# A change to a kernel

A Trainium2 kernel in raw Bass for eight cores. Each change is traced through the code before it is run; then its result is given, and at the end why.

## The inputs

From the reference program:

~~~python
D_MODEL = 1024
BATCH = 8
SEQ = 4096
DEPTH = 1
HEAD_DIM = 64
A_HEADS = D_MODEL // (2 * HEAD_DIM)
A_KV_HEADS = max(1, A_HEADS // 4)
A_WINDOW = 128
B_HEADS = D_MODEL // (2 * HEAD_DIM)
B_PATTERNS = ((128, 1), (512, 4), (2048, 16))
BLOCK = 128
ROPE_THETA = 10000.0
EPS = 1e-6
NEG = -1e30
A_WIDTH = A_HEADS * HEAD_DIM
A_KV_WIDTH = A_KV_HEADS * HEAD_DIM
B_WIDTH = B_HEADS * HEAD_DIM
MIX_WIDTH = A_WIDTH + B_WIDTH
IN_SPLITS = (A_WIDTH, A_KV_WIDTH, A_KV_WIDTH, A_WIDTH, B_WIDTH, B_WIDTH, B_WIDTH, B_WIDTH)
IN_WIDTH = sum(IN_SPLITS)
def setup_inputs(seed: int = 0) -> dict:
    key = jax.random.key(seed)
    ks = jax.random.split(key, 10)
    f32 = jnp.float32
    x = jax.random.normal(ks[0], (BATCH, SEQ, D_MODEL), f32)
    norm_gain = 1.0 + 0.1 * jax.random.normal(ks[1], (DEPTH, D_MODEL), f32)
    w_in = jax.random.normal(ks[2], (DEPTH, D_MODEL, IN_WIDTH), f32) * D_MODEL ** -0.5
    q_norm_a = 1.0 + 0.1 * jax.random.normal(ks[3], (DEPTH, HEAD_DIM), f32)
    k_norm_a = 1.0 + 0.1 * jax.random.normal(ks[4], (DEPTH, HEAD_DIM), f32)
    sinks_a = 0.5 * jax.random.normal(ks[5], (DEPTH, A_HEADS), f32)
    q_norm_b = 1.0 + 0.1 * jax.random.normal(ks[6], (DEPTH, HEAD_DIM), f32)
    k_norm_b = 1.0 + 0.1 * jax.random.normal(ks[7], (DEPTH, HEAD_DIM), f32)
    w_out = jax.random.normal(ks[8], (DEPTH, MIX_WIDTH, D_MODEL), f32) * MIX_WIDTH ** -0.5
    return {"x": x, "norm_gain": norm_gain, "w_in": w_in,
            "q_norm_a": q_norm_a, "k_norm_a": k_norm_a, "sinks_a": sinks_a,
            "q_norm_b": q_norm_b, "k_norm_b": k_norm_b, "w_out": w_out}
~~~

## The kernel

This version passes the check below. Parts that the changes do not touch are left out, as marked.

~~~python
import math
import numpy as np
import ml_dtypes
import concourse.bass as bass
import concourse.mybir as mybir
from collections import namedtuple
from contextlib import ExitStack
from concourse.bass_utils import run_bass_kernel_spmd
F32 = mybir.dt.float32
BF16 = mybir.dt.bfloat16
AF = mybir.ActivationFunctionType
ALU = mybir.AluOpType
S = 4096
D = 1024
E_IN = 3328
NCORES = 8
EPS = 1e-6
TB = 512
NTB = S // TB
NR, NA, NJJ = 4, 4, 32
C_QA, C_KA, C_VA, C_GA, C_QB, C_KB, C_VB, C_GB = 0, 512, 640, 768, 1280, 1792, 2304, 2816
QA, QB, KB = ([(_c + 128 * _i, _g, _k, _t + _i) for _i in range(4)]
              for _c, _g, _k, _t in ((C_QA, 0, "q", 0), (C_QB, 2, "q", 4), (C_KB, 3, "k", 1)))
QK = [(C_KA, 1, "k", 0), QA[0], QA[1], KB[0], QA[2], QA[3], KB[1], QB[0], QB[1], KB[2], QB[2], KB[3], QB[3]]
NQK = len(QK)
# ... lines 26 to 30 left out
def make_groups():
    groups = []
    add = lambda n, kind, *which: groups.extend((n, kind, i) for i in which)
    add(0, "qk", 0, 1, 2)
    add(1, "turn", 0, 1, 2, 3)
    add(1, "qk", 0, 1, 2)
    for pair in ((3, 6), (4, 5)):
        for n in range(2):
            add(n, "qk", *pair)
    for n in range(2):
        add(n, "gate", 0, 1)
    add(0, "qk", 7, 8)
    add(1, "qk", 7, 8)
    for n in range(2):
        add(n, "gate", 2, 3)
    for i in range(2):
        add(i, "va", 0)
        add(0, "vb", 2 * i)
        add(0, "qk", 9 + i)
        add(0, "vb", 2 * i + 1)
        add(1, "qk", 9 + i)
    for n in range(2):
        add(n, "gate", 4, 5)
    for i in range(2):
        add(1, "vb", 2 * i)
        add(0, "qk", 11 + i)
        add(1, "vb", 2 * i + 1)
        add(1, "qk", 11 + i)
    for n in range(2):
        add(n, "gate", 6, 7)
    for n in range(2, NTB):
        for i in range(NQK):
            add(n, "qk", i)
# ... lines 64 to 70 left out
GROUPS = make_groups()
NG = len(GROUPS)
of_kind = lambda kind: [(_n, _i) for _n, _kind, _i in GROUPS if _kind == kind]
CHUNKS, VTILES, GATES = of_kind("qk"), of_kind("vb"), of_kind("gate")
CHAIN, VTILE, GATED = ({_x: _k for _k, _x in enumerate(_list)} for _list in (CHUNKS, VTILES, GATES))
TURNED = {_i: _g for _g, (_n, _kind, _i) in enumerate(GROUPS) if _kind == "turn"}
GEND = [1 + max(_g for _g in range(NG) if GROUPS[_g][0] == _n) for _n in range(NTB)]
FIRST_CHUNK = [0, 0] + [_n * NQK for _n in range(2, NTB)]
LAST_GATES = [(0, 6)] + [(_n, 4) for _n in range(2, NTB)]
LAST_CHUNKS = [2 * NQK - 1] + [(_n + 1) * NQK - 1 for _n in range(2, NTB)]
def chunks_beside(lag, all_gates):
    beside, left = [], []
    for n, kind, i in GROUPS:
        now = []
        if kind == "qk":
            left.append(CHAIN[n, i])
            now = left[:-lag]
        elif kind == "gate" and (all_gates or (n, i) in LAST_GATES):
            now = left
        left = left[len(now):]
        beside.append(now)
    return beside
def build_nc():
    nc = bass.Bass("TRN2", target_bir_lowering=False)
    dt = lambda name, shape, dtype, kind: nc.dram_tensor(name, shape, dtype, kind=kind).ap()
    x = dt("x", [S, D], F32, "ExternalInput")
    w_in = dt("w_in", [D, E_IN], F32, "ExternalInput")
    w_out = dt("w_out", [D, D], F32, "ExternalInput")
    gain_b = dt("gain_b", [128, D], F32, "ExternalInput")
    gvec = dt("gvec", [128, 4], F32, "ExternalInput")
    sinks_rep = dt("sinks_rep", [128, 4], F32, "ExternalInput")
    cosT = dt("cosT", [128, S], F32, "ExternalInput")
# ... lines 103 to 109 stand in the diff
    KTs = dt("KTs", [5, 128, S], BF16, "Internal")
    GTs = dt("GTs", [8, 128, S], BF16, "Internal")
    VAs = dt("VAs", [S, 128], BF16, "Internal")
    VBs = dt("VBs", [S, 4, 128], BF16, "Internal")
    MTs = dt("MTs", [8, 128, S // 2], BF16, "Internal")
    with ExitStack() as ctx:
        sem = lambda n: ctx.enter_context(nc.semaphore(n))
        sems = lambda n, k: [sem(f"{n}{i}") for i in range(k)]
        sb = lambda n, s, d: ctx.enter_context(nc.sbuf_tensor(n, s, d))
        early = dict(Qc0=sb("Qc0", [128, S // NWIN], BF16), Kc0=sb("Kc0", [128, S], BF16),
                     Gc0=sb("Gc0", [128, S // NWIN], BF16), V1_0=sb("V1_0", [128, 17, 128], BF16),
                     mask_a=sb("mask_a", [128, 2, 512], BF16), ones_sb=sb("ones_sb", [128, 64], BF16),
                     sinkb=sb("sinkb", [128, 4], F32))
        with ExitStack() as c1:
            PB = projection_buffers(nc, c1)
        AB = attention_buffers(nc, ctx, early)
        OB = output_buffers(nc, ctx)
# ... lines 127 to 133 stand in the diff
        def tensor(e):
            P["tensor"](e)
            A["tensor"](e)
            O["tensor"](e)
        def scalar(e):
            P["scalar"](e)
            A["scalar"](e)
            O["scalar"](e)
        def vector(e):
            P["vector"](e)
            A["vector"](e)
            O["vector"](e)
        def gpsimd(e):
            P["gpsimd"](e)
            A["gpsimd"](e)
        def sync(e):
            P["sync"](e, lambda: A["sync"](e, True))
            A["sync"](e, False)
            O["sync"](e)
        with nc.Block() as block:
            block.tensor(tensor)
            block.scalar(scalar)
            block.vector(vector)
# ... lines 157 to 179 stand in the diff
        kp16=[sb(f"kp16_{i}", [128, TB], BF16) for i in range(NKP)],
# ... lines 181 to 200 stand in the diff
    s_tr, s_x0, s_x1v, s_x1s = sem("s_tr"), sem("s_x0"), sem("s_x1v"), sem("s_x1s")
    is_q = lambda k: QK[CHUNKS[k][1]][2] == "q"
    position = lambda n, i: CHAIN[n, i] - FIRST_CHUNK[n]
    qs_of_slot = lambda k: sum(is_q(x) for x in range(k % NSO, k + 1, NSO))
    ks_upto = lambda k: sum(not is_q(x) for x in range(k + 1))
    def wait_o16_free(e, k):
        if k >= NSO:
            if is_q(k - NSO):
                e.wait_ge(d_o16[k % NSO], 16 * qs_of_slot(k - NSO))
            else:
                e.wait_ge(s_kp, ks_upto(k - NSO))
    def wait_pj_free(e, g):
        if g < NPJ:
            return
        n, kind, i = GROUPS[g - NPJ]
        if kind == "qk":
            e.wait_ge(s_ta, CHAIN[n, i] + 1)
        elif kind == "vb":
            e.wait_ge(s_vb, VTILE[n, i] + 1)
        elif kind == "va":
            e.wait_ge(s_va, n + 1)
        elif kind == "turn":
# ... lines 223 to 228 stand in the diff
        if n == 0:
            e.wait_ge(s_x0, 4)
        elif n == 1:
            e.wait_ge(s_x1v, 2)
            e.wait_ge(s_x1s, 2)
        else:
            wait_turned(e, n)
    def wait_turned(e, n):
        e.wait_ge(d_xsT[n % NXB], 64 * len(range(n, 1, -NXB)))
    def load_x_tile(e, k):
        xv = T["x"].rearrange("(n j a r) d -> n r a j d", j=NJJ, a=NA, r=NR)
        for a in range(NA):
            e.dma_start(out=xt[k % NXT][32 * a:32 * a + 32, :], in_=xv[k // 4][k % 4][a]).then_inc(d_xt[k % NXT], 16)
    def stored(e, n):
        for s in range(NSO):
            e.wait_ge(d_o16[s], 16 * sum(is_q(k) for k in range(s, n * NQK, NSO)))
        for s in range(NKP):
            e.wait_ge(d_kp[s], 16 * len(range(s, ks_upto(n * NQK - 1), NKP)))
        for s in range(NSG):
            e.wait_ge(d_g16[s], 16 * len(range(s, n * 8, NSG)))
        for s in range(NVS):
            e.wait_ge(d_vst[s], 16 * len(range(s, n * 4, NVS)))
        for s in range(2):
            e.wait_ge(d_vast[s], 16 * len(range(s, n, 2)))
    def tensor(e):
        def project_fm(n, g, col):
            wait_pj_free(e, g)
            wait_xsT(e, n)
            if n == 0:
                e.wait_ge(d_w[wblock(col)], 16)
            for dc in range(8):
# ... lines 260 to 274 stand in the diff
                e.wait_ge(d_w[wblock(C_VB)], 16)
                e.wait_ge(d_w[wblock(C_VB + 256)], 16)
            for dc in range(8):
                i = e.matmul(pj(g)[:], lhsT=xsT[n % NXB][:, dc, j * 128:(j + 1) * 128], rhs=w16[:, dc, C_VB:C_VB + 512],
                             start=(dc == 0), stop=(dc == 7))
            i.then_inc(s_pj, 1)
        def project_va(n, g):
            wait_pj_free(e, g)
            for j in range(4):
                for dc in range(8):
                    i = e.matmul(pj(g)[:, 128 * j:128 * j + 128], lhsT=xsT[n % NXB][:, dc, j * 128:(j + 1) * 128],
                                 rhs=w16[:, dc, C_VA:C_VA + 128], start=(dc == 0), stop=(dc == 7))
            i.then_inc(s_pj, 1)
        def turn_x(g, j):
            wait_pj_free(e, g)
            e.wait_ge(s_xs16, 4 + j + 1)
            for c in range(8):
                i = e.transpose(out=tr_ps[g % NPJ][:, c, :], in_=xs16[j][:, c * 128:(c + 1) * 128], identity=ident_sb[:])
            i.then_inc(s_pj, 1)
        e.wait_ge(d_ident, 16)
        for j in range(4):
            e.wait_ge(s_xs16, j + 1)
            for c in range(8):
                i = e.transpose(out=tr_ps[j][:, c, :], in_=xs16[j][:, c * 128:(c + 1) * 128], identity=ident_sb[:])
            i.then_inc(s_tr, 1)
        for g, (n, kind, i) in enumerate(GROUPS):
            if kind == "qk":
                project_fm(n, g, QK[i][0])
            elif kind == "vb":
                project_vb(n, g, i)
            elif kind == "va":
                project_va(n, g)
            elif kind == "turn":
                turn_x(g, i)
# ... lines 309 to 315 stand in the diff
            if k >= 1:
                e.wait_ge(s_ss, k)
            e.activation(out=junk16[:], in_=xt[k % NXT][:], func=AF.Square, accum_out=ss[:, k:k + 1]).then_inc(s_ss, 1)
        def rms(k0, k1):
            e.wait_ge(s_ss, k1)
            e.activation(out=rstd[:, k0:k1], in_=ss[:, k0:k1], func=AF.Ln, scale=1.0 / D, bias=EPS).then_inc(s_ln, k1 - k0)
            e.wait_ge(s_ln, k1)
            e.activation(out=rstd[:, k0:k1], in_=rstd[:, k0:k1], func=AF.Exp, scale=-0.5).then_inc(s_rs, k1 - k0)
        def square_and_copy(n, g, i):
            k = CHAIN[n, i]
# ... lines 326 to 337 stand in the diff
        def inverse_norm(k):
            cs = k % NCH
            e.wait_ge(s_ms, k + 1)
            if k >= NCH:
                e.wait_ge(s_o16, k - NCH + 1)
            e.activation(out=rinv[cs][:], in_=ms_ps[k % 2][:], func=AF.Ln, bias=EPS).then_inc(s_lnv, 1)
            e.wait_ge(s_lnv, k + 1)
            e.activation(out=rinv[cs][:], in_=rinv[cs][:], func=AF.Exp, scale=-0.5,
                         bias=(-math.log(8.0) if is_q(k) else 0.0)).then_inc(s_rinv, 1)
        def gate(g, x):
            s = x % NSG
            e.wait_ge(s_pj, g + 1)
            if x >= NSG:
                e.wait_ge(d_g16[s], 16 * (x // NSG))
            e.activation(out=g16[s][:], in_=pj(g)[:], func=AF.Silu).then_inc(s_g16, 1)
        def store_gate(x):
            n, gi = GATES[x]
            e.wait_ge(s_g16, x + 1)
            e.dma_start(out=T["GTs"][gi][:, n * TB:(n + 1) * TB], in_=g16[x % NSG][:]).then_inc(d_g16[x % NSG], 16)
        def keep_turned(j):
            e.wait_ge(s_tr, j + 1)
            e.activation(out=xsT[0][:, :, j * 128:(j + 1) * 128], in_=tr_ps[j][:], func=AF.Copy).then_inc(s_x0, 1)
        def keep_second(g, j):
            e.wait_ge(s_pj, g + 1)
            e.activation(out=xsT[1][:, :, j * 128:(j + 1) * 128], in_=tr_ps[g % NPJ][:], func=AF.Copy).then_inc(s_x1s, 1)
        e.dma_start(out=ident_sb[:], in_=T["ident"]).then_inc(d_ident, 16)
        e.dma_start(out=gainb[:], in_=T["gain_b"]).then_inc(d_gain, 16)
# ... lines 365 to 371 left out
        beside = chunks_beside(2, True)
        for g, (n, kind, i) in enumerate(GROUPS):
            if kind == "qk" and i == 0 and 1 < n < NTB - 1:
                rms(4 * (n + 1), 4 * (n + 2))
            for k in beside[g]:
                inverse_norm(k)
            if kind == "qk":
# ... lines 379 to 389 left out
            elif kind == "gate":
# ... lines 391 to 396 left out
                elif 1 < n < NTB - 2 and i >= 4:
                    squares(4 * (n + 2) + i - 4)
        store_gate(len(GATES) - 1)
    def vector(e):
        def scale_x(k):
            e.wait_ge(s_rs, k + 1)
            if k >= 4:
                if k < 8:
                    e.wait_ge(s_tr, k - 3)
                elif k < 12:
                    e.wait_ge(s_pj, TURNED[k - 8] + 1)
# ... lines 408 to 411 left out
            e.scalar_tensor_tensor(out=xs16[k % 4][:], in0=xt[k % NXT][:], scalar=rstd[:, k:k + 1], in1=gainb[:],
                                   op0=ALU.mult, op1=ALU.mult).then_inc(s_xs16, 1)
        def rotate_cos(n, g, i):
            k = CHAIN[n, i]
            cs, gc = k % NCH, QK[i][1]
            e.wait_ge(s_qc, k + 1)
            if i == 0:
                e.wait_ge(d_cs[n % 2], 32 * (n // 2 + 1))
            if k >= NCH:
                e.wait_ge(s_tc, k - NCH + 1)
            e.scalar_tensor_tensor(out=ta[cs][:], in0=pj(g)[:], scalar=gv[:, gc:gc + 1], in1=cosb[n % 2][:],
# ... lines 423 to 432 stand in the diff
            if k >= NCH:
                e.wait_ge(s_o16, k - NCH + 1)
            e.tensor_tensor(out=tc[k % NCH][:], in0=ta[k % NCH][:], in1=tb[k % NCH][:], op=ALU.add).then_inc(s_tc, 1)
        def normalise(k):
# ... lines 437 to 439 left out
            e.tensor_tensor(out=o16[k % NSO][:], in0=tc[k % NCH][:], in1=rinv[k % NCH][:],
                            op=ALU.mult).then_inc(s_o16, 1)
        def copy_vb(n, g, j):
            k = VTILE[n, j]
            e.wait_ge(s_pj, g + 1)
            if k >= NVS:
                e.wait_ge(d_vst[k % NVS], 16 * (k // NVS))
            e.tensor_copy(out=vst[k % NVS][:], in_=pj(g)[:].rearrange("p (m e) -> p m e", m=4)).then_inc(s_vb, 1)
        def copy_va(n, g):
            e.wait_ge(s_pj, g + 1)
            if n >= 2:
                e.wait_ge(d_vast[n % 2], 16 * (n // 2))
            e.tensor_copy(out=vast[n % 2][:], in_=pj(g)[:].rearrange("p (j e) -> p j e", j=4)).then_inc(s_va, 1)
        def keep_turned(j):
            e.wait_ge(s_tr, j + 1)
            e.tensor_copy(out=xsT[0][:, :, j * 128:(j + 1) * 128], in_=tr_ps[j][:]).then_inc(s_x0, 1)
        def keep_second(g, j):
            e.wait_ge(s_pj, g + 1)
            e.tensor_copy(out=xsT[1][:, :, j * 128:(j + 1) * 128], in_=tr_ps[g % NPJ][:]).then_inc(s_x1v, 1)
        scale_x(0)
        scale_x(1)
        keep_turned(0)
# ... lines 462 to 468 stand in the diff
            elif kind == "va":
                copy_va(n, g)
            elif kind == "turn":
# ... lines 472 to 481 stand in the diff
                normalise(k)
            if kind == "qk":
                p = position(n, i)
                if n < 2 and 20 <= p < 24:
                    scale_x(8 + p - 20)
                elif 1 < n < NTB - 1 and i in (1, 3, 5, 7):
# ... lines 488 to 493 stand in the diff
            if x >= NKP:
                e.wait_ge(d_kp[x % NKP], 16 * (x // NKP))
            e.tensor_copy(out=kp16[x % NKP][:].rearrange("p (j a r) -> p r a j", a=NA, r=NR),
                          in_=o16[k % NSO][:].rearrange("p (r a j) -> p r a j", a=NA, r=NR)).then_inc(s_kp, 1)
        for b, c in enumerate(WCOLS):
            if b < 2:
                e.wait_ge(d_xt[b], 64)
            elif b == 2:
                e.wait_ge(d_xt[1], 128)
# ... lines 503 to 510 stand in the diff
        vav = T["VAs"].rearrange("(n j a r) e -> n a j r e", j=NJJ, a=NA, r=NR)
        def load_x(k):
            if k >= NXT:
                e.wait_ge(s_xs16, k - NXT + 1)
            load_x_tile(e, k)
        def load_tables(n):
            if n >= 2:
                e.wait_ge(s_tb, CHAIN[n - 2, NQK - 1] + 1)
            e.dma_start(out=cosb[n % 2][:], in_=T["cosT"][:, n * TB:(n + 1) * TB]).then_inc(d_cs[n % 2], 16)
            e.dma_start(out=sinb[n % 2][:], in_=T["sinT"][:, n * TB:(n + 1) * TB]).then_inc(d_cs[n % 2], 16)
        def store_qk(k):
            n, i = CHUNKS[k]
            cols = slice(n * TB, (n + 1) * TB)
            if is_q(k):
                e.wait_ge(s_o16, k + 1)
                e.dma_start(out=T["QTs"][QK[i][3]][:, cols], in_=o16[k % NSO][:]).then_inc(d_o16[k % NSO], 16)
            else:
                x = ks_upto(k) - 1
                e.wait_ge(s_kp, x + 1)
                e.dma_start(out=T["KTs"][QK[i][3]][:, cols], in_=kp16[x % NKP][:]).then_inc(d_kp[x % NKP], 16)
        def store_vb(n, j):
            k = VTILE[n, j]
            e.wait_ge(s_vb, k + 1)
            e.dma_start(out=vbv[n][j], in_=vst[k % NVS][:]).then_inc(d_vst[k % NVS], 16)
        def store_va(n):
            e.wait_ge(s_va, n + 1)
            e.dma_start(out=vav[n], in_=vast[n % 2][:]).then_inc(d_vast[n % 2], 16)
        def turn_x(k):
            n, j = k // 4, k % 4
            e.wait_ge(s_xs16, k + 1)
            if n >= NXB and j == 0:
                e.wait_ge(s_pj, GEND[n - NXB])
# ... lines 543 to 556 stand in the diff
            for k in beside[g]:
                store_qk(k)
            if kind == "qk":
                p = position(n, i)
                if n < 2 and 12 <= p < 16:
# ... lines 562 to 567 left out
                if 1 < n < NTB - 1 and i in (3, 5, 7, 9):
                    turn_x(4 * (n + 1) + (i - 3) // 2)
                    if n + 2 < NTB:
                        load_x(4 * (n + 2) + (i - 3) // 2)
            elif kind == "vb":
                store_vb(n, i)
            elif kind == "va":
                store_va(n)
            elif kind == "gate" and i == 4 and n == NTB - 2:
                load_first_pair()
    return dict(tensor=tensor, scalar=scalar, vector=vector, gpsimd=gpsimd, sync=sync, stored=stored,
                s_pj=s_pj, s_g16=s_g16, s_lnv=s_lnv, s_tb=s_tb, s_va=s_va)
M_A1, M_B1, M_B4, M_B4F, M_B16, M_B16F = range(6)
NMASK = 6
LAG, NP = 3, 6
NWIN, NU = 2, 16
Job = namedtuple("Job", "u w c dil n r half mask col0 group first last")
Group = namedtuple("Group", "u w c kind n r last fin")
def make_jobs():
    jobs, groups = [], []
    for u in range(NU):
# ... lines 589 to 599 left out
        for kind, n, r, work in plans:
            for i, (dil, jn, jr, half, mask, col0) in enumerate(work):
                jobs.append(Job(u, w, c, dil, jn, jr, half, mask, col0, len(groups), i == 0, i == len(work) - 1))
            fin = sum(g.kind == "tok" for g in groups)
# ... lines 604 to 608 left out
NFIN = sum(g.kind == "tok" for g in GROUPS_OUT)
UEND = [1 + max(k for k, j in enumerate(JOBS) if j.u == u) for u in range(NU)]
FEND = [4 * (u + 1) for u in range(NU)]
KLOAD = [6 * (u // 8) + (u % 8 // 2 if u % 8 < 4 else u % 8 - 2) for u in range(NU)]
# ... lines 613 to 615 left out
NMX = 4
def attention_buffers(nc, ctx, E):
    sb = lambda n, s, d: ctx.enter_context(nc.sbuf_tensor(n, s, d))
    W = S // NWIN
    B = dict(E)
    B["Pb"] = [sb(f"Pb{i}", [128, 2, 512], BF16) for i in range(NP)]
    B["tot"] = [sb(f"tot{i}", [128, 2, TB], F32) for i in range(2)]
    B["Rt"] = [sb(f"Rt{i}", [128, TB], F32) for i in range(2)]
    B["M1"] = [sb(f"M1_{i}", [128, TB], F32) for i in range(2)]
    B["Mx"] = [sb(f"Mx{i}", [128, TB], BF16) for i in range(NMX)]
    B["Qc"] = [E["Qc0"], sb("Qc1", [128, W], BF16)]
    B["Kc"] = [E["Kc0"], sb("Kc1", [128, S], BF16)]
    B["Gc"] = [E["Gc0"], sb("Gc1", [128, W], BF16)]
    B["V1"] = [E["V1_0"], sb("V1_1", [128, 17, 128], BF16)]
    B["V4"] = [sb(f"V4_{i}", [128, 4, 5, 128], BF16) for i in range(2)]
    B["V16"] = [sb(f"V16_{i}", [128, 16, 2, 128], BF16) for i in range(2)]
    B["mask_b"] = sb("mask_b", [128, NMASK - 1, 2, 512], BF16)
    B["acc"] = sb("acc", [128, 2, W], F32)
    B["mixw"] = sb("mixw", [128, 8, W], BF16)
    B["wo16"] = sb("wo16", [128, 8, D], BF16)
    ps = lambda n: ctx.enter_context(nc.psum_tensor(n, [128, 2, 512], F32))
    B["st_ps"] = [ps(f"st_ps{i}") for i in range(2)]
    B["ol_ps"] = [ps(f"ol_ps{i}") for i in range(2)]
    return B
def attend(nc, sem, sems, T, B, P, d_wo):
    W = S // NWIN
    mask_a, mask_b, sinkb, ones_sb, wo16 = B["mask_a"], B["mask_b"], B["sinkb"], B["ones_sb"], B["wo16"]
    Qc, Kc, Gc, V1, V4, V16 = B["Qc"], B["Kc"], B["Gc"], B["V1"], B["V4"], B["V16"]
    Pb, acc, tot, Rt, M1, Mx, mixw, st_ps, ol_ps = (B[n] for n in ("Pb", "acc", "tot", "Rt", "M1", "Mx", "mixw", "st_ps", "ol_ps"))
    d_c2, d_mb = sem("d_c2"), sem("d_mb")
    d_q, d_k, d_g, d_mx = sems("d_q", 2), sems("d_k", 2), sems("d_g", 2), sems("d_mx", NMX)
    d_v1, d_v4, d_v16 = sems("d_v1", 2), sems("d_v4", 2), sems("d_v16", 2)
    s_sink, s_ones = sem("s_sink"), sem("s_ones")
    s_st, s_exp, s_mask, s_pv = sem("s_st"), sem("s_exp"), sem("s_mask"), sem("s_pv")
# ... lines 650 to 657 stand in the diff
        return sum(G.c >= 4 for G in GROUPS_OUT[:g])
    def wait_banks_free(e, g):
        if g < 2:
            return
        if GROUPS_OUT[g - 2].c >= 4:
            e.wait_ge(s_read, b_groups(g - 1))
        else:
            e.wait_ge(s_m1, GROUPS_OUT[g - 2].fin + 1)
    def tensor(e):
        def scores(k):
            J = JOBS[k]
            sl, st, keys = J.u % 2, st_ps[k % 2], Kc[KLOAD[J.u] % 2]
            if k == 0:
# ... lines 671 to 677 stand in the diff
            quarter = lambda t: t.rearrange("p (n r i) -> p n r i", r=NR, i=128)
            def qk(t0, queries, col, width):
                for h in range(2):
                    p = slice(64 * h, 64 * h + 64)
                    i = e.matmul(st[:, h, col:col + width], lhsT=keys[p, t0:t0 + 127 * J.dil + 1:J.dil],
                                 rhs=queries(Qc[sl][p, :]), start=True, stop=True)
                return i
            nq = J.n - 4 * J.w
            if J.dil == 1:
                def run(kb, qb, m, col):
                    return qk(TB * J.n + 128 * kb, lambda t: tokens(t)[:, nq, :, 8 * qb:8 * (qb + m)], col, 128 * m)
# ... lines 689 to 693 left out
            elif J.dil == 4:
                def res(n, r, col):
                    return qk(TB * n + r, lambda t: quarter(t)[:, nq, r, :], col, 128)
# ... lines 697 to 703 left out
            else:
                def res16(w, a, col):
                    return qk(W * w + 4 * a + J.r, lambda t: tokens(t)[:, :, 4 * J.r + a, :], col, 128)
# ... lines 707 to 714 left out
        def values(k):
            J = JOBS[k]
            sl, pb, ol = J.u % 2, Pb[k % NP], ol_ps[J.group % 2]
            first_of_unit = k == 0 or JOBS[k - 1].u != J.u
            e.wait_ge(s_mask, k + 1)
            if J.dil == 16 and first_of_unit:
                e.wait_ge(d_v16[sl], 256 * sum(v % 8 >= 4 for v in range(sl, J.u + 1, 2)))
            if J.dil == 1 and J.half == 0 and J.n == 4 * J.w:
                values_loaded(e, J.u)
            if J.dil == 4 and J.half == 0 and J.n == 4 * J.w:
                e.wait_ge(d_v4[sl], 64 * sum(v % 8 >= 4 for v in range(sl, J.u + 1, 2)))
            if k == 0:
                e.wait_ge(s_ones, 1)
                e.wait_ge(P["s_lnv"], NTB * NQK)
                e.wait_ge(P["s_tb"], NTB * NQK)
                e.wait_ge(P["s_va"], NTB)
# ... lines 731 to 755 left out
            elif J.dil == 4:
                def res(n, r, col):
                    tile = heads(V4[sl][:, r, n - 4 * J.w + 1, :])
# ... lines 759 to 792 left out
    def scalar(e):
# ... lines 794 to 796 left out
        def exponentials(k):
            J = JOBS[k]
# ... lines 799 to 802 left out
        def reciprocal(g):
            G = GROUPS_OUT[g]
# ... lines 805 to 821 left out
    def vector(e):
        def mask(k):
            J = JOBS[k]
# ... lines 825 to 830 left out
            e.tensor_tensor(out=Pb[k % NP][:, :, J.col0:], in0=Pb[k % NP][:, :, J.col0:],
                            in1=m[:, :, J.col0:], op=ALU.mult).then_inc(s_mask, 1)
        def keep_residues(g):
            G = GROUPS_OUT[g]
# ... lines 835 to 837 left out
            dst = acc[:].rearrange("p t (n r i) -> p t n r i", r=NR, i=128)[:, :, :, G.r, :]
            src = ol_ps[g % 2][:].rearrange("p t (n i) -> p t n i", i=128)
            e.tensor_copy(out=dst, in_=src).then_inc(s_read, 1)
        def add_residues(g):
            G = GROUPS_OUT[g]
# ... lines 843 to 847 left out
            e.tensor_tensor(out=tot[f % 2][:], in0=ol_ps[g % 2][:], in1=acc[:, :, TB * nq:TB * nq + TB],
                            op=ALU.add).then_inc(s_read, 1)
        def divide(g):
            G = GROUPS_OUT[g]
# ... lines 852 to 856 left out
            e.tensor_tensor(out=M1[f % 2][:], in0=num, in1=Rt[f % 2][:], op=ALU.mult).then_inc(s_m1, 1)
# ... lines 858 to 867 left out
    def gpsimd(e):
        e.memset(ones_sb[:], 1.0).then_inc(s_ones, 1)
        wo_view = T["w_out"].rearrange("(c p) e -> p c e", p=128)
        for G in GROUPS_OUT:
# ... lines 872 to 874 left out
            if f == 8:
                P["stored"](e, NTB)
                e.wait_ge(P["s_pj"], NG)
# ... lines 878 to 881 left out
            if G.w == 0:
                if f >= NMX:
                    e.wait_ge(d_mx[b], 16 * (f // NMX))
                e.tensor_tensor(out=Mx[b][:], in0=M1[f % 2][:], in1=Gc[G.u % 2][:, TB * nq:TB * nq + TB], op=ALU.mult).then_inc(s_mg, 1)
                e.wait_ge(s_mg, f + 1)
                e.dma_start(out=T["MTs"][G.c][:, TB * G.n:TB * G.n + TB], in_=Mx[b][:]).then_inc(d_mx[b], 16)
            else:
                e.tensor_tensor(out=mixw[:, G.c, TB * nq:TB * nq + TB], in0=M1[f % 2][:], in1=Gc[G.u % 2][:, TB * nq:TB * nq + TB],
                                op=ALU.mult).then_inc(s_mg, 1)
        for b in range(NMX):
            e.wait_ge(d_mx[b], 16 * (NFIN // 2 // NMX))
    def mixed(e, n):
        f = FEND[8 * (n // 4) + 6] + n % 4
        if n < NTB // 2:
            e.wait_ge(d_mx[f % NMX], 16 * (f // NMX + 1))
        else:
            e.wait_ge(s_mg, f + 1)
    def done(e, b):
        if b < 2:
            e.wait_ge(s_exp, NJ)
# ... lines 902 to 907 stand in the diff
            sl = i % 2
            if i >= 2:
# ... lines 910 to 926 stand in the diff
            if i >= 2:
                e.wait_ge(s_pv, UEND[last_of(VLOAD, i - 2)])
            t1, n1 = (W * w - 128, 17) if w else (0, 16)
            e.dma_start(out=V1[sl][:, 17 - n1:, :], in_=v_rows(0 if c < 4 else c - 3)[t1:W * (w + 1), :].rearrange(
                "(b i) e -> i b e", i=128)).then_inc(d_v1[sl], 16)
# ... lines 932 to 935 left out
        def load_values16(u):
            w, c, sl = u // 8, u % 8, u % 2
            wait_strided_free(u)
            keys = v_rows(c - 3)[0:W * (w + 1), :].rearrange("(b i r) e -> r i b e", i=128, r=16)
            for r in range(16):
                e.dma_start(out=V16[sl][:, r, 0:w + 1, :], in_=keys[r]).then_inc(d_v16[sl], 16)
        def load_values4(u):
            w, c, sl = u // 8, u % 8, u % 2
            wait_strided_free(u)
            t4, n4 = (W - TB, 5) if w else (0, 4)
            keys = v_rows(c - 3)[t4:W * (w + 1), :].rearrange("(b i r) e -> r i b e", i=128, r=4)
            for r in range(4):
                e.dma_start(out=V4[sl][:, r, 5 - n4:, :], in_=keys[r]).then_inc(d_v4[sl], 16)
        def load_gates(u):
            if u >= 2:
                e.wait_ge(s_mg, FEND[u - 2])
            e.dma_start(out=Gc[u % 2][:], in_=T["GTs"][u % 8][:, W * (u // 8):W * (u // 8) + W]).then_inc(d_g[u % 2], 16)
        if first:
            P["stored"](e, NTB // 2)
            e.dma_start(out=mask_a[:], in_=T["masks"][M_A1]).then_inc(d_c2, 16)
            e.dma_start(out=sinkb[:], in_=T["sinks_rep"]).then_inc(d_c2, 16)
# ... lines 957 to 961 left out
        e.wait_ge(P["s_pj"], NG)
        for u in range(1, NU):
            c = u % 8
            if first_of(KLOAD, u):
# ... lines 966 to 979 left out
            if u == 1:
                P["stored"](e, NTB)
                e.dma_start(out=mask_b[:], in_=T["masks"][1:].rearrange("m p h f -> p m h f")).then_inc(d_mb, 16)
    return dict(tensor=tensor, scalar=scalar, vector=vector, gpsimd=gpsimd, sync=sync, mixed=mixed, done=done)
def output_buffers(nc, ctx):
    sb = lambda n, s, d: ctx.enter_context(nc.sbuf_tensor(n, s, d))
    return dict(mt=[sb(f"mt{i}", [128, 8, TB], BF16) for i in range(2)],
                x3=[sb(f"x3_{i}", [128, D], F32) for i in range(NX)])
NX = 4
def output(nc, sem, sems, T, B, A, d_wo):
    NT = 4 * NTB
    mt, x3, wo16, mixw = B["mt"], B["x3"], B["wo16"], B["mixw"]
    o3 = [B["acc"][:].rearrange("p t (i d) -> p (t i) d", d=D)[:, i, :] for i in range(4)]
    op_ps = B["st_ps"] + B["ol_ps"]
    d_mt, d_x3, d_o3 = sems("d_mt", 2), sems("d_x3", NX), sems("d_o3", 4)
    s_op, s_o3 = sem("s_op"), sem("s_o3")
    def tensor(e):
        e.wait_ge(d_wo, 8 * 16)
        for k in range(NT):
            n, j, pb = k // 4, k % 4, op_ps[k % 4]
            if n < NTB // 2:
# ... lines 1001 to 1003 left out
            rows = mt[n % 2][:, :, j * 128:(j + 1) * 128] if n < NTB // 2 else mixw[:, :, (4 * (n - NTB // 2) + j) * 128:][:, :, :128]
# ... lines 1005 to 1021 left out
    def scalar(e):
        ov = T["out"].rearrange("(n j a r) d -> n r a j d", j=NJJ, a=NA, r=NR)
# ... lines 1024 to 1029 left out
    def sync(e):
        xv = T["x"].rearrange("(n j a r) d -> n r a j d", j=NJJ, a=NA, r=NR)
        mt_view = T["MTs"].rearrange("c p t -> p c t")
        def load_mt(n):
# ... lines 1034 to 1036 left out
            e.dma_start(out=mt[n % 2][:], in_=mt_view[:, :, n * TB:(n + 1) * TB]).then_inc(d_mt[n % 2], 16)
# ... lines 1038 to 1045 left out
        for n in range(NTB):
            if n + 1 < NTB // 2:
# ... lines 1048 to 1050 left out
                if k + NX < NT:
                    load_x(k + NX)
    return dict(tensor=tensor, scalar=scalar, vector=vector, sync=sync)
_NC_CACHE = {}
# ... lines 1055 to 1060 stand in the diff
    pos = token_order().astype(np.float32)
    ang = (pos[:, None] * inv[None, :]).astype(np.float32)
    cos = np.cos(ang.astype(np.float64)).astype(np.float32)
# ... lines 1064 to 1070 stand in the diff
    keys = lambda t0, dil=1: t0 + dil * np.arange(128)
    def seen(k, q, dil, reach):
        d = q[None, :] - k[:, None]
        return ((d >= 0) & (d <= reach * dil) & (d % dil == 0)).astype(np.float32)
    def row(reach):
        return np.concatenate([seen(keys(384), runs(1, 0), 1, reach), seen(keys(512), runs(1, 0, 2), 1, reach),
                               seen(keys(640), runs(1, 1), 1, reach)], axis=1)
    q4, q16 = tok[1].reshape(NR, -1)[0], tok[4:8, 0].reshape(-1)
    prev4, diag4 = seen(keys(0, 4), q4, 4, 128), seen(keys(512, 4), q4, 4, 128)
    prev16, diag16 = seen(keys(0, 16), q16, 16, 128), seen(keys(2048, 16), q16, 16, 128)
    tiles = {M_A1: row(127), M_B1: row(128), M_B4: np.concatenate([prev4, diag4] * 2, axis=1),
# ... lines 1082 to 1098 stand in the diff
        _NC_CACHE["nc"] = build_nc()
    nc = _NC_CACHE["nc"]
    cst = _consts()
# ... lines 1102 to 1110 stand in the diff
    return np.stack([np.asarray(r["out"], dtype=np.float32) for r in res.results], axis=0)
~~~

## The check

Each version is built for the chip and then run in the instruction-level simulator with its race detector on. The run must end, and the outputs must be finite and agree with the reference within bounds. A version can fail by a data race, a semaphore race, a deadlock, NaN or inf, wrong values, a read of memory that it has not written, or a refusal by the build. The simulator fills memory that was never written with NaN and refuses most reads of bytes that still belong to an earlier tile.

## Change 1, to the kernel above

~~~diff
--- before.py
+++ after.py
@@ -103,7 +103,6 @@
     sinT = dt("sinT", [128, S], F32, "ExternalInput")
     masks = dt("masks", [NMASK, 128, 2, 512], BF16, "ExternalInput")
     bones = dt("bones", [128, 128], BF16, "ExternalInput")
-    rmat = dt("rmat", [128, 128], BF16, "ExternalInput")
     ident = dt("ident", [128, 128], BF16, "ExternalInput")
     out = dt("out", [S, D], F32, "ExternalOutput")
     QTs = dt("QTs", [8, 128, S], BF16, "Internal")
@@ -127,7 +126,7 @@
         OB.update(st_ps=AB["st_ps"], ol_ps=AB["ol_ps"], wo16=AB["wo16"], acc=AB["acc"], mixw=AB["mixw"])
         d_wo = sem("d_wo")
         P = project(nc, sem, sems, dict(x=x, w_in=w_in, gain_b=gain_b, gvec=gvec, cosT=cosT, sinT=sinT, bones=bones,
-                                        rmat=rmat, ident=ident, QTs=QTs, KTs=KTs, GTs=GTs, VAs=VAs, VBs=VBs), PB)
+                                        ident=ident, QTs=QTs, KTs=KTs, GTs=GTs, VAs=VAs, VBs=VBs), PB)
         A = attend(nc, sem, sems, dict(masks=masks, sinks_rep=sinks_rep, w_out=w_out, QTs=QTs, KTs=KTs, GTs=GTs,
                                        VAs=VAs, VBs=VBs, MTs=MTs), AB, P, d_wo)
         O = output(nc, sem, sems, dict(x=x, MTs=MTs, out=out), OB, A, d_wo)
@@ -157,23 +156,23 @@
             block.gpsimd(gpsimd)
             block.sync(sync)
     return nc
-NXT, NXB, NCH, NSO, NSG, NVS, NPJ, NKP = 4, 3, 5, 6, 4, 4, 4, 2
+NXT, NXB, NCH, NSO, NSG, NSQ, NVS, NPJ, NKP = 4, 3, 5, 6, 4, 3, 3, 6, 2
 def projection_buffers(nc, c1):
     sb = lambda n, s, d: c1.enter_context(nc.sbuf_tensor(n, s, d))
     with ExitStack() as c0:
-        tr_ps = [c0.enter_context(nc.psum_tensor(f"tr_ps{i}", [128, 8, 128], BF16)) for i in range(4)]
+        tr_ps = [c0.enter_context(nc.psum_tensor(f"tr_ps{i}", [128, 8, 128], BF16)) for i in range(NPJ)]
     ps = lambda n, s: c1.enter_context(nc.psum_tensor(n, s, F32))
     return dict(
         w16=sb("w16", [128, 8, E_IN], BF16), gainb=sb("gainb", [128, D], F32), gv=sb("gv", [128, 4], F32),
-        bones_sb=sb("bones_sb", [128, 128], BF16), rmat_sb=sb("rmat_sb", [128, 128], BF16),
-        ident_sb=sb("ident_sb", [128, 128], BF16),
+        bones_sb=sb("bones_sb", [128, 128], BF16), ident_sb=sb("ident_sb", [128, 128], BF16),
         xt=[sb(f"xt{i}", [128, D], F32) for i in range(NXT)],
         xs16=[sb(f"xs16_{i}", [128, D], BF16) for i in range(4)],
         junk16=sb("junk16", [128, D], BF16), ss=sb("ss", [128, 32], F32), rstd=sb("rstd", [128, 32], F32),
         xsT=[sb(f"xsT{i}", [128, 8, TB], BF16) for i in range(NXB)],
         cosb=[sb(f"cosb{i}", [128, TB], F32) for i in range(2)], sinb=[sb(f"sinb{i}", [128, TB], F32) for i in range(2)],
-        sq16=[sb(f"sq16_{i}", [128, TB], BF16) for i in range(NCH)],
+        sq16=[sb(f"sq16_{i}", [128, TB], BF16) for i in range(NSQ)],
         qc16=[sb(f"qc16_{i}", [128, TB], BF16) for i in range(NCH)],
+        qr16=[sb(f"qr16_{i}", [128, TB], BF16) for i in range(NCH)],
         rinv=[sb(f"rinv{i}", [128, TB], F32) for i in range(NCH)], ta=[sb(f"ta{i}", [128, TB], F32) for i in range(NCH)],
         tb=[sb(f"tb{i}", [128, TB], F32) for i in range(NCH)], tc=[sb(f"tc{i}", [128, TB], F32) for i in range(NCH)],
         o16=[sb(f"o16_{i}", [128, TB], BF16) for i in range(NSO)],
@@ -181,20 +180,21 @@
         g16=[sb(f"g16_{i}", [128, TB], BF16) for i in range(NSG)],
         vst=[sb(f"vst{i}", [128, 4, 128], BF16) for i in range(NVS)], vast=[sb(f"vast{i}", [128, 4, 128], BF16) for i in range(2)],
         tr_ps=tr_ps, pj_ps=[ps(f"pj_ps{i}", [128, TB]) for i in range(NPJ)],
-        ms_ps=[ps(f"ms_ps{i}", [128, TB]) for i in range(2)], rot_ps=[ps(f"rot_ps{i}", [128, TB]) for i in range(2)])
+        ms_ps=[ps(f"ms_ps{i}", [128, TB]) for i in range(2)])
 def project(nc, sem, sems, T, B):
-    w16, gainb, gv, bones_sb, rmat_sb, ident_sb = (B[n] for n in ("w16", "gainb", "gv", "bones_sb", "rmat_sb", "ident_sb"))
+    w16, gainb, gv, bones_sb, ident_sb = (B[n] for n in ("w16", "gainb", "gv", "bones_sb", "ident_sb"))
     xt, xs16, junk16, ss, rstd, xsT = (B[n] for n in ("xt", "xs16", "junk16", "ss", "rstd", "xsT"))
-    cosb, sinb, sq16, qc16, rinv, ta, tb, tc = (B[n] for n in ("cosb", "sinb", "sq16", "qc16", "rinv", "ta", "tb", "tc"))
+    cosb, sinb, sq16, qc16, qr16, rinv, ta, tb, tc = (
+        B[n] for n in ("cosb", "sinb", "sq16", "qc16", "qr16", "rinv", "ta", "tb", "tc"))
     o16, kp16, g16, vst, vast = (B[n] for n in ("o16", "kp16", "g16", "vst", "vast"))
-    tr_ps, pj_ps, ms_ps, rot_ps = (B[n] for n in ("tr_ps", "pj_ps", "ms_ps", "rot_ps"))
+    tr_ps, pj_ps, ms_ps = (B[n] for n in ("tr_ps", "pj_ps", "ms_ps"))
     d_w, d_ident, d_gain = sems("d_w", len(WCOLS)), sem("d_ident"), sem("d_gain")
     d_xt, d_cs = sems("d_xt", NXT), sems("d_cs", 2)
-    d_const = sem("d_const")
+    d_const, d_qr = sem("d_const"), sems("d_qr", NCH)
     d_o16, d_kp, d_g16, d_vst = sems("d_o16", NSO), sems("d_kp", NKP), sems("d_g16", NSG), sems("d_vst", NVS)
     d_vast, d_xsT = sems("d_vast", 2), sems("d_xsT", NXB)
     s_ss, s_ln, s_rs, s_xs16 = sem("s_ss"), sem("s_lnss"), sem("s_rstd"), sem("s_xs16")
-    s_pj, s_ms, s_rot = sem("s_pj"), sem("s_ms"), sem("s_rot")
+    s_pj, s_ms = sem("s_pj"), sem("s_ms")
     s_sq, s_qc, s_lnv, s_rinv = sem("s_sq"), sem("s_qc"), sem("s_lnv"), sem("s_rinv")
     s_ta, s_tb, s_tc, s_o16, s_kp = sem("s_ta"), sem("s_tb"), sem("s_tc"), sem("s_o16"), sem("s_kp")
     s_g16, s_vb, s_va = sem("s_g16"), sem("s_vb"), sem("s_va")
@@ -223,6 +223,8 @@
             e.wait_ge(s_x1s if i % 2 else s_x1v, i // 2 + 1)
         else:
             e.wait_ge(s_g16, GATED[n, i] + 1)
+    def wait_halves_swapped(e, k):
+        e.wait_ge(d_qr[k % NCH], 32 * (k // NCH + 1))
     def pj(g):
         return pj_ps[g % NPJ]
     def wait_xsT(e, n):
@@ -260,15 +262,11 @@
                 i = e.matmul(pj(g)[:], lhsT=w16[:, dc, col:col + 128], rhs=xsT[n % NXB][:, dc, :],
                              start=(dc == 0), stop=(dc == 7))
             i.then_inc(s_pj, 1)
-        def norm_and_rotate(k):
+        def mean_squares(k):
             e.wait_ge(s_sq, k + 1)
             if k >= 2:
                 e.wait_ge(s_lnv, k - 1)
-            e.matmul(ms_ps[k % 2][:], lhsT=bones_sb[:], rhs=sq16[k % NCH][:], start=True, stop=True).then_inc(s_ms, 1)
-            e.wait_ge(s_qc, k + 1)
-            if k >= 2:
-                e.wait_ge(s_tb, k - 1)
-            e.matmul(rot_ps[k % 2][:], lhsT=rmat_sb[:], rhs=qc16[k % NCH][:], start=True, stop=True).then_inc(s_rot, 1)
+            e.matmul(ms_ps[k % 2][:], lhsT=bones_sb[:], rhs=sq16[k % NSQ][:], start=True, stop=True).then_inc(s_ms, 1)
         def project_vb(n, g, j):
             wait_pj_free(e, g)
             if n == 0:
@@ -309,7 +307,7 @@
             else:
                 project_fm(n, g, GATE[i])
             if g and GROUPS[g - 1][1] == "qk":
-                norm_and_rotate(CHAIN[GROUPS[g - 1][0], GROUPS[g - 1][2]])
+                mean_squares(CHAIN[GROUPS[g - 1][0], GROUPS[g - 1][2]])
     def scalar(e):
         def squares(k):
             e.wait_ge(d_xt[k % NXT], 64 * (k // NXT + 1))
@@ -326,12 +324,12 @@
             cs = k % NCH
             e.wait_ge(s_pj, g + 1)
             if k == 0:
-                e.wait_ge(d_const, 3 * 16)
+                e.wait_ge(d_const, 2 * 16)
+            if k >= NSQ:
+                e.wait_ge(s_ms, k - NSQ + 1)
+            e.activation(out=sq16[k % NSQ][:], in_=pj(g)[:], func=AF.Square).then_inc(s_sq, 1)
             if k >= NCH:
-                e.wait_ge(s_ms, k - NCH + 1)
-            e.activation(out=sq16[cs][:], in_=pj(g)[:], func=AF.Square).then_inc(s_sq, 1)
-            if k >= NCH:
-                e.wait_ge(s_rot, k - NCH + 1)
+                wait_halves_swapped(e, k - NCH)
             gc = QK[i][1]
             e.activation(out=qc16[cs][:], in_=pj(g)[:], func=AF.Identity,
                          scale=gv[:, gc:gc + 1]).then_inc(s_qc, 1)
@@ -423,10 +421,10 @@
                                    op0=ALU.mult, op1=ALU.mult).then_inc(s_ta, 1)
         def rotate_sin(k):
             n = CHUNKS[k][0]
-            e.wait_ge(s_rot, k + 1)
+            wait_halves_swapped(e, k)
             if k >= NCH:
                 e.wait_ge(s_tc, k - NCH + 1)
-            e.tensor_tensor(out=tb[k % NCH][:], in0=rot_ps[k % 2][:], in1=sinb[n % 2][:], op=ALU.mult).then_inc(s_tb, 1)
+            e.tensor_tensor(out=tb[k % NCH][:], in0=qr16[k % NCH][:], in1=sinb[n % 2][:], op=ALU.mult).then_inc(s_tb, 1)
         def add(k):
             e.wait_ge(s_ta, k + 1)
             e.wait_ge(s_tb, k + 1)
@@ -462,7 +460,7 @@
         scale_x(2)
         keep_turned(1)
         scale_x(3)
-        added, beside = chunks_beside(1, True), chunks_beside(3, True)
+        turned, added, beside = chunks_beside(2, True), chunks_beside(3, True), chunks_beside(4, True)
         for g, (n, kind, i) in enumerate(GROUPS):
             if kind == "vb":
                 copy_vb(n, g, i)
@@ -472,10 +470,10 @@
                 scale_x(4 + i)
                 if i % 2 == 0:
                     keep_second(g, i)
-            if g and GROUPS[g - 1][1] == "qk":
-                rotate_sin(CHAIN[GROUPS[g - 1][0], GROUPS[g - 1][2]])
             if kind == "qk":
                 rotate_cos(n, g, i)
+            for k in turned[g]:
+                rotate_sin(k)
             for k in added[g]:
                 add(k)
             for k in beside[g]:
@@ -488,6 +486,12 @@
                     scale_x(4 * (n + 1) + i // 2)
     def gpsimd(e):
         w_view = T["w_in"].rearrange("(c p) e -> p c e", p=128)
+        def swap_halves(k):
+            e.wait_ge(s_qc, k + 1)
+            if k >= NCH:
+                e.wait_ge(s_tb, k - NCH + 1)
+            for p in (0, 64):
+                e.dma_start(out=qr16[k % NCH][p:p + 64, :], in_=qc16[k % NCH][64 - p:128 - p, :]).then_inc(d_qr[k % NCH], 16)
         def to_token_order(k):
             x = ks_upto(k) - 1
             e.wait_ge(s_o16, k + 1)
@@ -503,8 +507,9 @@
             e.dma_start(out=w16[:, :, c:c + 256], in_=w_view[:, :, c:c + 256]).then_inc(d_w[b], 16)
         for k in range(NTB * NQK):
             p = position(*CHUNKS[k])
-            for x in range(k - 4, k + 1) if k in LAST_CHUNKS else (k - 4,):
-                if p >= 4 and not is_q(x):
+            swap_halves(k)
+            for x in range(k - 5, k + 1) if k in LAST_CHUNKS else (k - 5,):
+                if p >= 5 and not is_q(x):
                     to_token_order(x)
     def sync(e, load_first_pair):
         vbv = T["VBs"].rearrange("(n j a r) m e -> n r a j m e", j=NJJ, a=NA, r=NR)
@@ -543,14 +548,14 @@
             e.dma_start_transpose(out=xsT[n % NXB][:, :, j * 128:(j + 1) * 128], in_=xs16[k % 4][:]).then_inc(d_xsT[n % NXB], 16)
         for k in range(2):
             load_x(k)
-        for dst, src in ((gv, "gvec"), (bones_sb, "bones"), (rmat_sb, "rmat")):
+        for dst, src in ((gv, "gvec"), (bones_sb, "bones")):
             e.dma_start(out=dst[:], in_=T[src]).then_inc(d_const, 16)
         e.wait_ge(d_xt[1], 64)
         load_tables(0)
         for k in range(4, 8):
             load_x(k)
         load_tables(1)
-        beside = chunks_beside(5, False)
+        beside = chunks_beside(6, False)
         for g, (n, kind, i) in enumerate(GROUPS):
             if kind == "qk" and i == 0 and 1 < n < NTB - 1:
                 load_tables(n + 1)
@@ -650,8 +655,7 @@
     s_read = sem("s_read")
     s_ln, s_rec, s_m1, s_mg = sem("s_ln"), sem("s_rec"), sem("s_m1"), sem("s_mg")
     def keys_loaded(e, u):
-        i = KLOAD[u]
-        e.wait_ge(d_k[i % 2], 16 * sum(2 if x % 6 < 2 else 1 for x in range(i % 2, i + 1, 2)))
+        e.wait_ge(d_k[KLOAD[u] % 2], 32 * (KLOAD[u] // 2 + 1))
     def values_loaded(e, u):
         e.wait_ge(d_v1[VLOAD[u] % 2], 16 * (VLOAD[u] // 2 + 1))
     def b_groups(g):
@@ -671,7 +675,7 @@
                 e.wait_ge(P["s_g16"], 8 * NTB)
             if k == 0 or JOBS[k - 1].u != J.u:
                 keys_loaded(e, J.u)
-                e.wait_ge(d_q[sl], 16 * (J.u // 2 + 1))
+                e.wait_ge(d_q[sl], 32 * (J.u // 2 + 1))
             if k >= 2:
                 e.wait_ge(s_exp, k - 1)
             tokens = lambda t: t.rearrange("p (n q j) -> p n q j", q=16, j=NJJ)
@@ -902,6 +906,7 @@
         else:
             e.wait_ge(s_read, b_groups(len(GROUPS_OUT)))
     def sync(e, first):
+        of_head = lambda t, h: t.rearrange("(t h i) s -> h t i s", t=2, h=2)[h]
         v_rows = lambda m: T["VBs"][:, m - 1, :] if m else T["VAs"]
         def load_keys(u):
             w, c, i = u // 8, u % 8, KLOAD[u]
@@ -910,17 +915,16 @@
                 e.wait_ge(s_st, UEND[last_of(KLOAD, i - 2)])
             k0 = 0 if w == 0 or c >= 4 else W - TB
             ks = slice(k0, W * (w + 1))
-            if c < 4:
-                src = T["KTs"][0][64 * (c // 2):64 * (c // 2) + 64, ks]
-                e.dma_start(out=Kc[sl][0:64, ks], in_=src).then_inc(d_k[sl], 16)
-                e.dma_start(out=Kc[sl][64:128, ks], in_=src).then_inc(d_k[sl], 16)
-            else:
-                e.dma_start(out=Kc[sl][:, ks], in_=T["KTs"][c - 3][:, ks]).then_inc(d_k[sl], 16)
+            for h in range(2):
+                src = of_head(T["KTs"][0], c // 2) if c < 4 else of_head(T["KTs"][c - 3], h)
+                e.dma_start(out=Kc[sl][64 * h:64 * h + 64, ks], in_=src[:, :, ks]).then_inc(d_k[sl], 16)
         def load_queries(u):
             w, c, sl = u // 8, u % 8, u % 2
             if u >= 2:
                 e.wait_ge(s_st, UEND[u - 2])
-            e.dma_start(out=Qc[sl][:], in_=T["QTs"][c][:, W * w:W * w + W]).then_inc(d_q[sl], 16)
+            for h in range(2):
+                e.dma_start(out=Qc[sl][64 * h:64 * h + 64, :],
+                            in_=of_head(T["QTs"][c], h)[:, :, W * w:W * w + W]).then_inc(d_q[sl], 16)
         def load_values(u):
             w, c, i = u // 8, u % 8, VLOAD[u]
             sl = i % 2
@@ -1055,6 +1059,8 @@
 def token_order():
     n, r, a, j = np.meshgrid(np.arange(NTB), np.arange(NR), np.arange(NA), np.arange(NJJ), indexing="ij")
     return (TB * n + 16 * j + 4 * a + r).reshape(-1)
+def features():
+    return np.arange(128).reshape(2, 2, 32).transpose(1, 0, 2).reshape(-1)
 def _consts():
     half = 32
     inv = (np.float32(10000.0) ** (-np.arange(half, dtype=np.float32) / np.float32(half))).astype(np.float32)
@@ -1064,7 +1070,7 @@
     sin = np.sin(ang.astype(np.float64)).astype(np.float32)
     idx = np.arange(128) % 32
     cosT = np.ascontiguousarray(cos[:, idx].T)
-    sinT = np.ascontiguousarray(sin[:, idx].T)
+    sinT = np.ascontiguousarray((sin[:, idx] * np.where(np.arange(128) < 64, -1, 1)).T.astype(np.float32))
     bf = ml_dtypes.bfloat16
     tok = token_order().reshape(NTB, NR * NA, NJJ)
     runs = lambda n, b, m=1: tok[n, :, 8 * b:8 * (b + m)].reshape(-1)
@@ -1082,17 +1088,9 @@
              M_B4F: np.concatenate([diag4] * 4, axis=1), M_B16: np.concatenate([prev16, diag16] * 2, axis=1),
              M_B16F: np.concatenate([diag16] * 4, axis=1)}
     masks = np.stack([np.stack([tiles[i], tiles[i]], axis=1) for i in range(NMASK)]).astype(bf)
-    head = np.arange(128) // 64
+    head = features() // 64
     bones = ((head[:, None] == head[None, :]).astype(np.float32) / 64.0).astype(bf)
-    rmat = np.zeros((128, 128), np.float32)
-    for do in range(128):
-        h, d = do // 64, do % 64
-        if d < 32:
-            rmat[h * 64 + d + 32, do] = -1.0
-        else:
-            rmat[h * 64 + d - 32, do] = 1.0
-    rmat = rmat.astype(bf)
-    return dict(cosT=cosT, sinT=sinT, masks=masks, bones=bones, rmat=rmat, ident=np.eye(128, dtype=np.float32).astype(bf))
+    return dict(cosT=cosT, sinT=sinT, masks=masks, bones=bones, ident=np.eye(128, dtype=np.float32).astype(bf))
 def kernel(x, norm_gain, w_in, q_norm_a, k_norm_a, sinks_a, q_norm_b, k_norm_b, w_out):
     x = np.asarray(x, dtype=np.float32)
     if "nc" not in _NC_CACHE:
@@ -1102,9 +1100,12 @@
     f32 = lambda a: np.ascontiguousarray(np.asarray(a, dtype=np.float32))
     gain_b = np.ascontiguousarray(np.broadcast_to(f32(norm_gain).reshape(1, D), (128, D)))
     gvec = np.stack([np.tile(f32(q_norm_a).reshape(64), 2), np.tile(f32(k_norm_a).reshape(64), 2),
-                     np.tile(f32(q_norm_b).reshape(64), 2), np.tile(f32(k_norm_b).reshape(64), 2)], axis=1)
+                     np.tile(f32(q_norm_b).reshape(64), 2), np.tile(f32(k_norm_b).reshape(64), 2)], axis=1)[features()]
+    columns = np.arange(E_IN)
+    for c, _, _, _ in QK:
+        columns[c:c + 128] = c + features()
     sinks_rep = np.ascontiguousarray(np.repeat(f32(sinks_a).reshape(4, 2).T, 64, axis=0))
-    common = dict(w_in=f32(w_in).reshape(D, E_IN), w_out=f32(w_out).reshape(D, D), gain_b=gain_b,
+    common = dict(w_in=np.ascontiguousarray(f32(w_in).reshape(D, E_IN)[:, columns]), w_out=f32(w_out).reshape(D, D), gain_b=gain_b,
                   gvec=np.ascontiguousarray(gvec), sinks_rep=sinks_rep, **cst)
     in_maps = [dict(x=np.ascontiguousarray(x[i]), **common) for i in range(NCORES)]
     res = run_bass_kernel_spmd(nc, in_maps, core_ids=list(range(NCORES)))
~~~

### Trace

1. The hunks, in order.
- `rmat` goes as a DRAM input and as a `project` argument.
- `NPJ` 4 to 6, `NVS` 4 to 3, new `NSQ` = 3. `tr_ps` and `pj_ps` have six banks, `rot_ps` goes, `sq16` has 3 slots, and `qr16` is new with 5.
- `s_rot` goes; `d_qr` (5) arrives with `wait_halves_swapped`.
- `norm_and_rotate` becomes `mean_squares`.
- Scalar: `d_const` 48 to 32; the `sq16` and `qc16` slot waits change.
- Vector: `rotate_sin` reads `qr16`; lags become 2, 3, 4; the cosine comes before the sine.
- GpSimd: `swap_halves` DMAs; the token lag is 5.
- Sync: store lag 6, no rmat load.
- Attention: `d_k` and `d_q` count 32 per load, through `of_head`.
- Host: `features()` permutes weight columns, gains and `bones`; `sinT` is signed.

2. Is the permutation right? `features()` turns (head, half, i) into (half, head, i). Partitions 0-63 hold both heads' first halves. `qr16[p:p + 64]` takes `qc16[64 - p:128 - p]`: 0-63 from 64-127, and 64-127 from 0-63. The sign is -1 below 64, giving -x2 and +x1, as the old `rmat` did. `features() // 64` groups `bones` by head, and `gvec` is indexed the same way. `of_head(...)[h]` has shape [2, 32, S], so 64 rows return to (half, i) order for head h. For c < 4 both halves take kv head `c // 2`. Values agree. The DMA pairs a [64, n] destination with a [2, 32, n] source of equal element count; the Trainium skill does not say that the builder minds.

3. Is there SBUF space? Early buffers: 4096 + 8192 + 4096 + 4352 + 2048 + 128 + 16 = 22928 bytes per partition. Projection: w16 53248, gainb 4096, gv 16, two constants 512, xt 16384, xs16 8192, junk 2048, ss and rstd 256, xsT 24576, tables 8192, sq16 3072, qc16 5120, qr16 5120, rinv 10240, ta/tb/tc 30720, o16 6144, kp16 2048, g16 4096, vst 3072, vast 2048: 189200. The sum is 212128 against 208 KiB = 212992, which the Trainium skill's SBUF page gives as about what is usable. It fits with about 700 bytes over. PSUM: 6 + 2 banks, exactly 8.

4. `d_qr`. Swap 0 adds 16 twice; `rotate_sin(0)` waits 32. Swap 5 uses slot 0 and waits `s_tb` >= 1, so the sine of 0 has finished reading. Scalar's copy 5 overwrites `qc16[0]` after `d_qr[0]` >= 32. Swap 5 also needs `s_qc` >= 6, after that wait, so its increments cannot satisfy the earlier one. The last chunk 103, slot 3, waits 32 * 21 = 672. Reads and rewrites are closed.

5. Can the queues lock? GpSimd first issues the weight loads, whose waits need x tiles 0, 1 and 5. Tile 5 needs `s_xs16` >= 2, which vector gives before the group loop. At chunk c vector runs cos(c), sin(c-2), add(c-3), normalise(c-4). GpSimd at k swaps k and then turns k-5, normalised at chunk k-1 and needing only swap k-3. Normalise c-4 needs the store or turn of c-10; sync stores c-6 at c, and GpSimd turns c-10 at c-5. Scalar copy k needs `s_ms` >= k-2; tensor issues mean_squares(k-3) after the group following chunk k-3. At a gate flush with last chunk L, add(L) needs normalise(L-5), done at L-1. `LAST_CHUNKS` flushes L-5 to L. No cycle shows. Sync lines 562-567 are left out.

6. Smaller counts. `d_const` has two DMAs and 32 is waited. `copy_vb(3)` waits `d_vst[0]` >= 16, the store of tile 0, and `stored` uses the same `NVS`. Key loads: i = 0, 2, 4 bring `d_k[0]` to 32, 64, 96, matching `32 * (KLOAD[u] // 2 + 1)`. Queries match likewise.

7. Start of the six banks. Groups 0-2 wait `s_x0` >= 4, so every first transpose has been read. Turns at groups 3-6 use banks 3, 4, 5, 0, and group 6 waits `s_ta` >= 1 for group 0. Clean.

8. End of the six banks: who still reads `pj` when attention takes those banks? Per n there are 13 qk, 4 vb, 1 va and 8 gate groups; with 4 turns, NG = 8 * 26 + 4 = 212. Before, 208-211 sat in banks 0-3, exactly `st_ps`. Now 206, 207 are banks 2, 3, 208, 209 are 4, 5, and 210, 211 are 0, 1. `st_ps0` covers 0-1, `st_ps1` covers 2-3, `ol_ps0` 4-5 and `ol_ps1` 6-7 (`ms_ps`).

9. What do scores wait for? At k = 0, `e.wait_ge(P["s_g16"], 8 * NTB)`, plus keys and queries, which the first pair loads during n = 6 after only `stored(NTB // 2)`. At k = 1 nothing more; `s_exp` starts at k = 2. `s_g16` counts gate reads by scalar only. For the old layout to be ordered, 208-211 had to be gates 4-7. The order of the last block is in lines left out, but `LAST_GATES` names (n, 4) as the flush after the last chunk, as (0, 6) is in the pair; so 206 and 207 are most likely qk, vb or va groups, read by vector.

10. Is vector's read of 207 ordered otherwise? The old code had it by `wait_pj_free` for group 211 (207 = 211 - 4). Now 211 waits for 205, and no later group waits for 206 or 207. Take 207 as chunk 103: `rotate_cos` reads `pj(207)` in bank 3 and raises `s_ta` to 104, for which tensor does not wait. Scalar's inverse_norm(103) waits `s_o16` >= 99, the normalise of 98, which vector reaches at chunk 102, before cos(103). So the gates can all end with cos(103) pending. A vb or va copy there is likewise unordered with the scores.

11. Do the waits in `values(0)` help? `s_tb` >= 104 and `s_va` >= 8 would order vector, but with `LAG` = 3 they come after scores(1), which writes `st_ps[1]`, banks 2 and 3. The Trainium skill's PSUM page says a TensorE write and a VectorE read of one bank and quadrant at once is a collision error, not a stall. `ol_ps0` (208, 209, gates) and `ms_ps` (`s_lnv`) are covered.

12. Weighing: values, space, `d_qr` and queue order hold. The enlarged ring moves groups 206 and 207 under `st_ps1`, whose first write waits for gates alone. That rests on the unseen order of the last block; were 206 and 207 gates too, the version would hold, and its riskiest new access would be the `qr16` read, closed by `wait_halves_swapped`. The forecast is a data race between scores(1) and vector's last `pj` read.

Verdict before the run: it fails with a data race (chance of passing: 36 in 100).

### Result

The version failed with a data race.

~~~text
PsumBankConflict: PSUM bank conflict (core 0): PE WRITE(st_ps1) and the earlier DVE READ(pj_ps2) both use PSUM bank 2, partitions 0-31, and nothing orders them: the earlier instruction is DVE instruction #482 and engine PE is only synchronized with DVE instructions through #478.
Prior Instruction I-13092 : DVE TensorCopy out=[dt.bfloat16@vst1_set:[[512, 128], [1, 512]]] in=[dt.float32@pj_ps2_set:[[512, 128], [1, 512]]]  update:S[s_vb]++1
Current Instruction I-2716 :  PE Matmult out=[dt.float32@st_ps1_set:[[1024, 128], [1, 128]]] in=[dt.bfloat16@Qc0_set+16:[[2048, 64], [32, 16], [1, 8]], dt.bfloat16@Kc0_set+128:[[4096, 64], [1, 128]]] start_tensor_calc=True stop_tensor_calc=True tile_size=(64, 128) tile_position=(0, 0) 
~~~

## Trying a fix

Steps 9 to 11 found it. `vst1` and `pj_ps2` identify V tile 31 (31 % 3 = 1) in group 206 (206 % 6 = 2). `scores` must wait for vector's last `s_vb` and `s_ta`, covering banks 2 and 3 before `st_ps1`; `values(0)` is too late.

~~~diff
--- before.py
+++ after.py
@@ -582,5 +582,5 @@
                 load_first_pair()
     return dict(tensor=tensor, scalar=scalar, vector=vector, gpsimd=gpsimd, sync=sync, stored=stored,
-                s_pj=s_pj, s_g16=s_g16, s_lnv=s_lnv, s_tb=s_tb, s_va=s_va)
+                s_pj=s_pj, s_g16=s_g16, s_lnv=s_lnv, s_ta=s_ta, s_tb=s_tb, s_va=s_va, s_vb=s_vb)
 M_A1, M_B1, M_B4, M_B4F, M_B16, M_B16F = range(6)
 NMASK = 6
@@ -674,4 +674,7 @@
             if k == 0:
                 e.wait_ge(P["s_g16"], 8 * NTB)
+            if k == 1:
+                e.wait_ge(P["s_vb"], 4 * NTB)
+                e.wait_ge(P["s_ta"], NTB * NQK)
             if k == 0 or JOBS[k - 1].u != J.u:
                 keys_loaded(e, J.u)
~~~

The waits for 32 V copies and 104 cosine products order both possible vector readers of banks 2 and 3 before scores(1). Each count is the semaphore's total, so no later increment can race. Vector needs only projection work that does not wait for attention, so no cycle arises. Space and slots stay as they were. What remains is a hidden fault, such as an SBUF reuse or the reordered `of_head` loads; the printed waits make that less likely. Chance of passing: 87 in 100.

The patched version failed with a data race.

~~~text
PsumBankConflict: PSUM bank conflict (core 0): PE WRITE(st_ps1) and the earlier DVE READ(pj_ps3) both use PSUM bank 3, partitions 0-31, and nothing orders them: the earlier instruction is DVE instruction #483 and engine PE is only synchronized with DVE instructions through #482. Two engines may not access one 2048-byte PSUM bank within the same 32-partition quadrant at the same time, reads included and whether or not their bytes overlap (here partitions 0-127 on DVE and 0-127 on PE): the bank is one single-ported RAM per partition and the hardware does not arbitrate. On trn2 the NEFF runs to completion and NRT reports TRAINIUM_NC_ERROR_TYPE_PSUM_COLLISION (NRT_EXEC_COMPLETED_WITH_ERR, code 1004), a colliding read can return corrupted data and a colliding Activation or DVE write is mostly dropped; measured for every pairing of a PE write, an Activation read or write and a DVE read or write in one block, clean across quadrants and across banks. Order the two with a semaphore wait, or put them on different banks. (neuron-cc's scheduler fences such pairs, in a pass concourse does not run
~~~

### A second try, on top of the first

The first try's `s_vb` wait cured bank 2: its reader was DVE #482, and PE is now ordered through #482. The patch fell short at bank 3, because its guess that group 207 is chunk 103 was wrong. `pj_ps3` holds group 207, since 207 % 6 = 3, and DVE #483 reads it. The readers of `pj` on vector in that block are `rotate_cos`, `copy_vb` and `copy_va`. Tensor already waits for all 104 counts of `s_ta` and all 32 of `s_vb`, so #483 is neither of the first two. It is `copy_va` for block 7, whose `s_va` count of 8 tensor awaits only in `values(0)`, after scores(1) has written `st_ps1`. The repair needs `s_va` >= NTB at k == 1. Since #483 is the later instruction, that replaces the `s_ta` wait, and the `s_ta` export can go.

~~~diff
--- before.py
+++ after.py
@@ -582,5 +582,5 @@
                 load_first_pair()
     return dict(tensor=tensor, scalar=scalar, vector=vector, gpsimd=gpsimd, sync=sync, stored=stored,
-                s_pj=s_pj, s_g16=s_g16, s_lnv=s_lnv, s_ta=s_ta, s_tb=s_tb, s_va=s_va, s_vb=s_vb)
+                s_pj=s_pj, s_g16=s_g16, s_lnv=s_lnv, s_tb=s_tb, s_va=s_va, s_vb=s_vb)
 M_A1, M_B1, M_B4, M_B4F, M_B16, M_B16F = range(6)
 NMASK = 6
@@ -676,5 +676,5 @@
             if k == 1:
                 e.wait_ge(P["s_vb"], 4 * NTB)
-                e.wait_ge(P["s_ta"], NTB * NQK)
+                e.wait_ge(P["s_va"], NTB)
             if k == 0 or JOBS[k - 1].u != J.u:
                 keys_loaded(e, J.u)
~~~

`copy_va` adds one per block, so 8 is the whole total and nothing comes after it. The copy needs the projection of group 207 and an older store, both independent of attention, so the wait cannot close a cycle. Vector's earlier `pj` reads precede #483 in its queue, and gate reads stay covered by `s_g16`. Banks 2 and 3 are then closed; the risk left is a fault later in the run that these conflicts hid. Chance of passing: 88 in 100.

The patched version passed the check.

The run confirms that the `s_vb` and `s_va` waits order both vector reads before scores(1); a chip run was not made. The patch cures the fault and keeps the change. "both possible vector readers" in the first forecast is false: step 10 also allowed `copy_va`. The `s_ta` wait was a guess at left-out lines. No run tested whether `s_va` alone suffices.

## Why change 1 failed

The rule that decides is that two engines must not access one PSUM bank and quadrant at once; it stands in the message and on the Trainium skill's PSUM page. Before the change, with `NPJ` = 4, groups 210 and 211 reused the banks of 206 and 207 and waited for their readers in `wait_pj_free`, so tensor was ordered behind both. By that page a chip, given overlap, would raise `PSUM_COLLISION`, and the read could return wrong data (not run).

The trace in hindsight. Step 11 decided it: `scores(1)` writes banks 2 and 3 while the useful waits stand in `values(0)`.

Step 12 is false in "moves groups 206 and 207 under `st_ps1`": with `NPJ` = 4, 206 % 4 = 2 and 207 % 4 = 3, so they lay in banks 2 and 3 already. What vanished was the wait that 210 and 211 made for them.

Step 10's "Take 207 as chunk 103" was a guess over left-out lines, and the runs refute it: with the `s_ta` wait for all 104 chunks in place, bank 3 still conflicted, and the `s_va` wait in the patched version ended that. So 206 is the last vb group and 207 the last va group, the case that step 10 named in its closing sentence. Step 9 also rested on the unseen order of the last block, and rightly allowed qk, vb or va there. Step 11 rested on the unseen loop around `LAG`.

To carry over. When a ring of PSUM slots grows, list the last groups that no later group reuses, and check that the next phase's first write to those banks is ordered after every reader of them, by a wait on that reader's semaphore or on one that implies it; a wait for the final groups' semaphore need not cover them.
